# A change to a kernel

A Trainium2 kernel in Tile for eight cores. Each change is traced through the code before it is run; then its result is given, and at the end why.

## The inputs

From the reference program:

~~~python
D_MODEL = 2048
BATCH = 1
SEQ = 256
DEPTH = 1
HEAD_DIM = 128
SB_HEADS = 8
NSA_HEADS = 8
NSA_KV_GROUPS = 2
NSA_HPG = NSA_HEADS // NSA_KV_GROUPS
CMP_BLOCK = 32
CMP_STRIDE = 16
SLC_BLOCK = 64
N_SELECT = 16
WINDOW = 512
Q_BLOCK = 128
SLC_Q_BLOCK = 64
D_FF = 5632
NORM_EPS = 1e-6
NEG_INF = -1e30
FORCED_SCORE = 1e9
IN_SIZES = ([SB_HEADS * HEAD_DIM] * 3 + [NSA_HEADS * HEAD_DIM]
            + [NSA_KV_GROUPS * HEAD_DIM] * 6 + [3 * NSA_HEADS, 2 * D_MODEL])
IN_COLS = sum(IN_SIZES)
kernel_name = "hybrid_stickbreaking_nsa_macaron_block"
_drawn_inputs = setup_float32
def setup_float32(seed: int = 0) -> dict:
    key = jax.random.key(0)
    ks = jax.random.split(key, 22)
    f32 = jnp.float32
    L = DEPTH
    dense = lambda k, shape, fan_in: jax.random.normal(k, shape, f32) * fan_in ** -0.5
    gain = lambda k: 1.0 + 0.02 * jax.random.normal(k, (L, D_MODEL), f32)
    return {
        "x": jax.random.normal(ks[0], (BATCH, SEQ, D_MODEL), f32),
        "ffn1_pre_g": gain(ks[1]),
        "ffn1_w_in": dense(ks[2], (L, D_MODEL, 2 * D_FF), D_MODEL),
        "ffn1_w_out": dense(ks[3], (L, D_FF, D_MODEL), D_FF),
        "ffn1_post_g": gain(ks[4]),
        "mix_pre_g": gain(ks[5]),
        "w_in": dense(ks[6], (L, D_MODEL, IN_COLS), D_MODEL),
        "cmp_pos_k": 0.02 * jax.random.normal(ks[7], (L, CMP_BLOCK, HEAD_DIM), f32),
        "cmp_k_w1": dense(ks[8], (L, CMP_BLOCK * HEAD_DIM, HEAD_DIM), CMP_BLOCK * HEAD_DIM),
        "cmp_k_w2": dense(ks[9], (L, HEAD_DIM, HEAD_DIM), HEAD_DIM),
        "cmp_pos_v": 0.02 * jax.random.normal(ks[10], (L, CMP_BLOCK, HEAD_DIM), f32),
        "cmp_v_w1": dense(ks[11], (L, CMP_BLOCK * HEAD_DIM, HEAD_DIM), CMP_BLOCK * HEAD_DIM),
        "cmp_v_w2": dense(ks[12], (L, HEAD_DIM, HEAD_DIM), HEAD_DIM),
        "w_branch_sb": dense(ks[13], (L, SB_HEADS * HEAD_DIM, D_MODEL), SB_HEADS * HEAD_DIM),
        "w_branch_nsa": dense(ks[14], (L, NSA_HEADS * HEAD_DIM, D_MODEL), NSA_HEADS * HEAD_DIM),
        "w_out": dense(ks[15], (L, D_MODEL, D_MODEL), D_MODEL),
        "mix_post_g": gain(ks[16]),
        "ffn2_pre_g": gain(ks[17]),
        "ffn2_w_in": dense(ks[18], (L, D_MODEL, 2 * D_FF), D_MODEL),
        "ffn2_w_out": dense(ks[19], (L, D_FF, D_MODEL), D_FF),
        "ffn2_post_g": gain(ks[20]),
    }
def setup_float32(seed=0):
    import zlib
    import numpy as np
    out = dict(_drawn_inputs(seed))
    spreads = {}
    factors = {'ffn1_pre_g': 3.527,
     'ffn1_post_g': 5.35,
     'mix_pre_g': 3.046,
     'cmp_pos_k': 28.971,
     'cmp_pos_v': 27.742,
     'mix_post_g': 12.349,
     'ffn2_pre_g': 19.716,
     'ffn2_post_g': 36.948}
    for name, (base, spread) in spreads.items():
        noise = np.random.default_rng([zlib.crc32(name.encode()), seed]).standard_normal(out[name].shape)
        drawn = base * np.exp(spread * noise) if base else spread * noise
        out[name] = __import__('jax').numpy.asarray(drawn.astype(out[name].dtype))
    for name, factor in factors.items():
        out[name] = (out[name] * factor).astype(out[name].dtype)
    return out
def setup_inputs():
    return {k: jnp.asarray(v).astype(jnp.bfloat16) for k, v in setup_float32(0).items()}
~~~

## The kernel

This version passes the check below. Parts that the changes do not touch are left out, as marked.

~~~python
import numpy as np
import ml_dtypes
import concourse.bass as bass
import concourse.tile as tile
from concourse import mybir
bf = mybir.dt.bfloat16
f32 = mybir.dt.float32
A = mybir.AluOpType
AF = mybir.ActivationFunctionType
AX = mybir.AxisListType.X
ET = mybir.EngineType
NB = ml_dtypes.bfloat16
ALL = ("core_a", "core_b", "hbm")
SCALE = 128.0 ** -0.5
NEG = -1e30
EPS = 1e-6
def input_shard_spec():
    c2 = (None, None, ALL)
    c1 = (None, ALL)
    r1 = (None, ALL, None)
    return {
        "ffn2_w_out": c2, "w_branch_sb": c2, "w_branch_nsa": c2, "w_out": c2,
        "ffn1_post_g": c1, "mix_pre_g": c1, "mix_post_g": c1, "ffn2_pre_g": c1, "ffn2_post_g": c1,
        "ffn1_w_out": r1, "cmp_k_w1": r1, "cmp_v_w1": r1, "cmp_pos_k": r1, "cmp_pos_v": r1,
    }
def _common_table():
    i = np.arange(128)
    ident = np.eye(128)
    negtri = -(i[:, None] > i[None, :]).astype(np.float64)
    negones = -np.ones((128, 128))
    past = (i[:, None] < i[None, :]).astype(np.float64)
    negm = np.where(past > 0, 0.0, NEG)
    return np.concatenate([ident, negtri, negones, past, negm], axis=1).astype(NB)
def _sel_table():
    t = np.zeros((128, 4))
    for r in range(8):
        for i, w in enumerate((1.0, 1.0, 2.0, 1.0)):
            t[4 * r + i, i] = w / 2048
    return t.astype(NB)
def _head_table():
    out = np.zeros((8, 128, 336))
    q = np.arange(128)
    for h in range(8):
        s = 2.0 ** -(h + 1)
        out[h, :, 0:128] = -s * (q[:, None] + 128 - q[None, :])
        out[h, :, 128:256] = np.where(q[:, None] >= q[None, :], -s * (q[:, None] - q[None, :]), NEG)
        end = np.arange(15) * 16 + 31
        for half in range(2):
            d = (q + 128 * half)[:, None] - end[None, :]
            out[h, :, 256 + 16 * half: 271 + 16 * half] = np.where(d >= 0, -s * d, NEG)
            for b in range(3):
                out[h, :, 288 + 24 * half + 8 * b + h] = 1.0
        out[h, :31, 288 + h] = 0.0
    return out.astype(NB)
def kernel(tc, ins, outs):
    nc = tc.nc
    with tc.sbuf_pool(name="sb", bufs=1) as sb, tc.psum_pool(name="ps", bufs=1) as pp:
        with tc.manual_schedule(engines={ET.PE, ET.SP, ET.Activation, ET.DVE, ET.Pool}):
            _body(tc, nc, sb, pp, ins, outs)
def _body(tc, nc, sb, pp, ins, outs):
    x_in = ins["x"][0]
    out = outs[0][0]
    V, S, P = nc.vector, nc.scalar, nc.tensor
    common = nc.inline_tensor(_common_table(), "common_tab")
    heads = nc.inline_tensor(_head_table(), "head_tab")
    S.preload_act_table_set("natural_log_exp_and_others")
    names = {}
    def st(shape, dt=f32, name="t", tag="", bufs=None):
        names[name] = names.get(name, 0) + 1
        return sb.tile(shape, dt, name=f"{name}_{names[name]}", tag=tag, bufs=bufs)
    def ps(tag="mm", dt=f32):
        names["ps"] = names.get("ps", 0) + 1
        n = {"mm": 4, "y": 2, "st": 2}[tag]
        return pp.tile([128, 512 if dt == f32 else 1024], dt, name=f"ps_{names['ps']}", tag="p" + tag, bufs=n)
    begun = set()
    def mm(o, l, r, start, stop):
        first = o.tensor.name not in begun
        begun.add(o.tensor.name)
        P.matmul(o, l, r, start=first, stop=stop, skip_group_check=True)
    class Stream:
        def __init__(self, items):
            self.items = items
        def fill(self, n=None):
            n = len(self.items) if n is None else n
            for it in self.items[:n]:
                it()
            self.items = self.items[n:]
    cst = st([128, 640], bf, "cst")
    gst = st([16, 128], bf, "gst")
    nc.scalar.dma_start(out=gst[0:16, :], in_=ins["ffn1_pre_g"][0].rearrange("(k p) -> k p", p=128))
    nc.scalar.dma_start(out=cst[:, 0:128], in_=common[:, 0:128])
    xt = st([128, 2, 2048], bf, "xt", tag="x8")
    for c in range(2):
        for h in range(2):
            nc.sync.dma_start(out=xt[:, h, c * 1024:(c + 1) * 1024],
                              in_=x_in[h * 128:(h + 1) * 128, c * 1024:(c + 1) * 1024])
    zeros = st([128, 512], bf, "zeros")
    def warm_up(n):
        p = ps("st")
        for _ in range(n):
            mm(p[:], zeros[:, 0:128], zeros[:], True, True)
    V.memset(zeros[:], 0.0)
    warm_up(5)
    nc.scalar.dma_start(out=cst[:, 128:640], in_=common[:, 128:640])
    gst2 = st([16, 128], bf, "gst2")
    row = 0
    for nm in ("ffn1_post_g", "mix_pre_g", "mix_post_g", "ffn2_pre_g"):
        nc.scalar.dma_start(out=gst2[row:row + 2, :], in_=ins[nm][0].rearrange("(k p) -> k p", p=128))
        row += 2
    for nm in ("cmp_pos_k", "cmp_pos_v"):
        nc.scalar.dma_start(out=gst2[row:row + 4, :], in_=ins[nm][0])
        row += 4
    pid = nc.sync.partition_id()
    vpid = nc.vector.partition_id()
    ident, negtri, negones = cst[:, 0:128], cst[:, 128:256], cst[:, 256:384]
    past, negm = cst[:, 384:512], cst[:, 512:640]
    eps = st([128, 1], f32, "eps")
    V.memset(eps[:], EPS)
    one = st([128, 1], f32, "one")
    V.memset(one[:], 1.0)
    sel = st([128, 4, 128], f32, "sel")
    selrow = st([128, 4], bf, "selrow")
    nc.scalar.dma_start(out=selrow[:], in_=nc.inline_tensor(_sel_table(), "sel_tab")[:, :])
    ones1f = st([128, 128], f32, "ones1f")
    V.memset(ones1f[:], 1.0)
    h1 = st([128, 16, 256], bf, "h1", tag="h8")
    queue = []
    issued = []
    behind = []
    def load(dst, src):
        d = nc.sync.dma_start(out=dst, in_=src)
        if behind:
            tc.add_manual_dep(d.ins, behind.pop().ins.name,
                              mybir.DependencyInfo(mybir.DependencyClass.Sync, mybir.DependencyReason.DATA),
                              reason="let the exchange go first")
        n = 4
        if len(issued) >= n:
            tc.add_manual_dep(d.ins, issued[-n].ins.name,
                              mybir.DependencyInfo(mybir.DependencyClass.Sync, mybir.DependencyReason.DATA),
                              reason="pace")
        issued.append(d)
        return d
    def load_wi(w_in):
        wa = st([128, 16, 2, 256], bf, "wia", tag="wia")
        v = w_in[0].rearrange("(k p) (t c) -> p k t c", p=128, t=2)
        for k in range(0, 16, 4):
            for t in range(2):
                load(wa[:, k:k + 4, t, :], v[:, k:k + 4, t, bass.ds(pid * 704, 256)])
        return wa
    def load_wb(w_in):
        wb = st([128, 16, 960], bf, "wib", tag="wib")
        v = w_in[0].rearrange("(k p) (t c) -> p k t c", p=128, t=2)
        for k in range(0, 16, 2):
            for t in range(2):
                load(wb[:, k:k + 2, t * 512:t * 512 + 448], v[:, k:k + 2, t, bass.ds(pid * 704 + 256, 448)])
        return wb
    def load_wo(w_out, after):
        behind.append(after)
        wo = st([128, 44, 256], bf, "wo", tag="wo")
        v = w_out[0].rearrange("(r q) c -> q r c", q=704)
        for m in range(5):
            for r in range(0, 8, 4):
                load(wo[:, m * 8 + r:m * 8 + r + 4, :], v[m * 128:(m + 1) * 128, r:r + 4, :])
        v2 = w_out[0].rearrange("(j o q) c -> q j o c", q=704, o=2)
        for o in range(2):
            load(wo[o * 64:(o + 1) * 64, 40:44, :], v2[640:704, :, o, :])
        return wo
    xo = st([128, 2, 256], bf, "xo", tag="kT")
    wa1 = load_wi(ins["ffn1_w_in"])
    nc.sync.dma_start(out=xo[:], in_=x_in.rearrange("(h p) c -> p h c", p=128)[:, :, bass.ds(pid * 256, 256)])
    htab = st([128, 336], bf, "htab")
    nc.sync.dma_start(out=htab[:], in_=heads[bass.ds(pid, 1), :, :].rearrange("o p c -> p (o c)"))
    wb1 = load_wb(ins["ffn1_w_in"])
    wo1 = st([128, 6, 2048], bf, "wo1", tag="wo")
    nc.gpsimd.memset(wo1[64:128, 5, :], 0.0)
    wov1 = ins["ffn1_w_out"][0]
    for c in range(0, 2048, 512):
        load(wo1[:, 0:3, c:c + 512], wov1[0:384, c:c + 512].rearrange("(k p) c -> p k c", p=128))
        load(wo1[:, 3:5, c:c + 512], wov1[384:640, c:c + 512].rearrange("(k p) c -> p k c", p=128))
        load(wo1[0:64, 5, c:c + 512], wov1[640:704, c:c + 512])
    wq = st([128, 16, 4, 128], bf, "wq")
    wt = st([128, 16, 216], bf, "wt")
    mw = ins["w_in"][0].rearrange("(k p) c -> p k c", p=128)
    j = pid & 3
    g = pid // 4
    for k in range(0, 16, 4):
        load(wq[:, k:k + 4, 0, :], mw[:, k:k + 4, bass.ds(pid - pid + 4096 + j * 256 + (j // 3) * 256 + g * 128, 128)])
    for k in range(0, 16, 4):
        load(wt[:, k:k + 4, 0:128], mw[:, k:k + 4, bass.ds(pid * 128 + 2048, 128)])
    load(wt[:, :, 128:192], mw[:, :, bass.ds((j // 2) * 512 + g * 128 + (pid & 1) * 64 + 4864, 64)])
    load(wt[:, :, 192:216], mw[:, :, 5632:5656])
    for i, off in ((1, 3072), (2, 1024), (3, 0)):
        for k in range(0, 16, 4):
            load(wq[:, k:k + 4, i, :], mw[:, k:k + 4, bass.ds(pid * 128 + off, 128)])
    cw1 = st([128, 2, 4, 128], bf, "cw1")
    cw2 = st([128, 2, 128], bf, "cw2")
    for i, nm in enumerate(("k", "v")):
        load(cw1[:, i], ins[f"cmp_{nm}_w1"][0].rearrange("(i d) h -> d i h", d=128))
        load(cw2[:, i], ins[f"cmp_{nm}_w2"][0])
    gpost = st([128, 256], bf, "gpost")
    nc.sync.dma_start(out=gpost[:], in_=ins["ffn2_post_g"][0].partition_broadcast(128))
    act = st([128, 48, 256], bf, "act", tag="act")
    xh1 = st([128, 2, 8, 2, 128], bf, "xh1")
    stats = [st([128, 128], f32, f"stats{i}") for i in range(4)]
    cpart = st([128, 8, 60], f32, "cpart")
    fstat = [st([128, 8, 1], f32, f"fstat{i}") for i in range(2)]
    gv = st([128, 40], f32, "gv")
    p0 = ps("st", bf)
    P.transpose(p0[:, 0:16], gst[:], ident[0:16, 0:16])
    V.tensor_copy(gv[:, 0:16], p0[:, 0:16])
    g1, gp1, gn1, gp2, gn2 = gv[:, 0:16], gv[:, 16:18], gv[:, 18:20], gv[:, 20:22], gv[:, 22:24]
    sq4 = st([128, 2, 2], f32, "sq4")
    junk = st([128, 1024], bf, "junk", tag="junk")
    for c in range(2):
        for h in range(2):
            pt = ps("mm", bf)
            for i in range(8):
                f = c * 8 + i
                P.transpose(pt[:, i * 128:(i + 1) * 128], xt[:, h, f * 128:(f + 1) * 128], ident)
            V.tensor_tensor(h1[:, c * 8:(c + 1) * 8, h * 128:(h + 1) * 128], pt[:].rearrange("p (a b) -> p a b", a=8),
                            g1[:, c * 8:(c + 1) * 8].unsqueeze(2).to_broadcast([128, 8, 128]), op=A.mult)
            S.activation(junk[:], xt[:, h, c * 1024:(c + 1) * 1024], AF.Square, accum_out=sq4[:, c, h:h + 1])
    ssum = st([128, 2], f32, "ssum")
    V.tensor_tensor(ssum[:], sq4[:, 0], sq4[:, 1], op=A.add)
    rst = st([128, 2], f32, "rst")
    S.activation(rst[:], ssum[:], AF.Ln, bias=eps[:], scale=1.0 / 2048)
    S.activation(rst[:], rst[:], AF.Exp, scale=-0.5)
    diag = st([128, 2, 128], f32, "diag", tag="xg", bufs=2)
    for h in range(2):
        V.tensor_scalar(diag[:, h], ident, rst[:, h:h + 1], None, op0=A.mult)
    R1 = st([128, 256], f32, "R1", tag="bt", bufs=2)
    for t in stats:
        V.memset(t[:], 0.0)
    with tc.collective(replica_groups=[list(range(8))],
                       shared_outs=[act[:], xh1[:], cpart[:], *[s[:] for s in stats], *[f[:] for f in fstat]],
                       sems=60) as cc:
        nsem = [0]
        def send(dst, src, pat="R p f -> S p R f"):
            sem = cc.sems[nsem[0]]
            nsem[0] += 1
            inc = cc.remote_dma_broadcast_einops(dst, src, remote_sem=sem, repeat=pat)
            cc.wait_inc(sem, inc, acquire=[dst])
        def scatter(dst, src):
            sem = cc.sems[nsem[0]]
            nsem[0] += 1
            inc = cc.remote_dma_broadcast_einops(dst, src, remote_sem=sem, rearrange="R p S f -> S p R f")
            cc.wait_inc(sem, inc, acquire=[dst])
        def silu_mul(pg, pu, R, o, shape):
            t1 = st(shape, f32, "t1", tag="t1", bufs=2)
            V.tensor_tensor(t1[:], pg, R, op=A.mult)
            tcl = st(shape, f32, "tcl", tag="tcl", bufs=2)
            V.tensor_scalar(tcl[:], t1[:], -40.0, None, op0=A.max)
            S.activation(tcl[:], tcl[:], AF.Exp, scale=-1.0)
            S.activation(tcl[:], tcl[:], AF.Ln, bias=one[:shape[0]])
            S.activation(tcl[:], tcl[:], AF.Exp, scale=-1.0)
            t2 = st(shape, f32, "t2", tag="t2", bufs=2)
            V.tensor_tensor(t2[:], pu, R, op=A.mult)
            V.tensor_tensor(t1[:], t1[:], t2[:], op=A.mult)
            last = lambda: V.tensor_tensor(o, t1[:], tcl[:], op=A.mult)
            return last
        def unit_w(wa, wb, m, k):
            if m < 2:
                return [wa[:, k, t, m * 128:(m + 1) * 128] for t in range(2)]
            if m < 5:
                return [wb[:, k, t * 512 + (m - 2) * 128:t * 512 + (m - 1) * 128] for t in range(2)]
            return [wb[:, k, 384:512]]
        def join_rest(wb, k=0, n=16):
            V.tensor_copy(wb[:, k:k + n, 448:512], wb[:, k:k + n, 896:960])
        def unit_mm(pu, wa, wb, m, rhs, T, ks):
            for k in ks:
                for t, w in enumerate(unit_w(wa, wb, m, k)):
                    mm(pu[:, t * T:(t + 1) * T], w, rhs(k), k == 0, k == 15)
        pending = []
        def flush():
            while pending:
                pending.pop(0)()
        def silu_own(pu, m, hs=(0, 2)):
            a, b = hs[0] * 128, hs[1] * 128
            if m < 5:
                last = silu_mul(pu[:, a:b], pu[:, 256 + a:256 + b], R1[:, a:b], act[:, 40 + m, a:b], [128, b - a])
            else:
                last = silu_mul(pu[0:64, a:b], pu[64:128, a:b], R1[0:64, a:b], act[0:64, 45, a:b], [64, b - a])
            flush()
            pending.append(last)
        def unit_out(pu, m, R, T, off):
            if m < 5:
                a = st([128, T], bf, "au", tag="au", bufs=3)
                last = silu_mul(pu[:, 0:T], pu[:, T:2 * T], R, a[:], [128, T])
                dst = act[:, m * 8:(m + 1) * 8, off:off + T]
            else:
                a = st([64, T], bf, "ar", tag="ar", bufs=2)
                last = silu_mul(pu[0:64, 0:T], pu[64:128, 0:T], R[0:64], a[:], [64, T])
                dst = act[0:64, 40:48, off:off + T]
            flush()
            def done():
                last()
                send(dst, a[:])
            pending.append(done)
        def stack_rem(off, T):
            v = act[:, 40:48, off:off + T].rearrange("p (j o) t -> p o j t", o=2)
            V.tensor_copy(v[64:128, 0], v[0:64, 1])
        def wrow(kk):
            return kk if kk < 40 else 40 + (kk - 40) // 2
        def unit_ks(m):
            return range(m * 8, m * 8 + 8) if m < 5 else range(40, 48, 2)
        gg = st([128, 2, 128], bf, "gg")
        pcs = [st([128, 128], bf, f"pc{h}") for h in range(2)]
        V.memset(act[64:128, 45], 0.0)
        rhs1 = lambda k: h1[:, k, :]
        pu = [ps("y"), ps("y")]
        for k0 in range(0, 16, 4):
            for m in range(2):
                unit_mm(pu[m], wa1, wb1, m, rhs1, 256, range(k0, k0 + 4))
            if k0 == 8:
                pR = ps("st")
                for h in range(2):
                    mm(pR[:, h * 128:(h + 1) * 128], ones1f[:], diag[:, h], True, True)
                S.copy(R1[:], pR[:, 0:256])
        for m in range(2):
            silu_own(pu[m], m)
        flush()
        p0 = ps("st", bf)
        P.transpose(p0[:, 0:16], gst2[:], ident[0:16, 0:16])
        V.tensor_copy(gv[:, 16:32], p0[:, 0:16])
        V.tensor_scalar(gv[:, 16:18], gv[:, 16:18], 0.5, None, op0=A.mult)
        V.tensor_copy(sel[:], selrow[:].unsqueeze(2).to_broadcast([128, 4, 128]))
        po = ps("st", bf)
        for h in range(2):
            for c in range(2):
                P.transpose(po[:, (c * 2 + h) * 128:(c * 2 + h + 1) * 128], xo[:, h, c * 128:(c + 1) * 128], ident)
        xown = st([128, 2, 256], f32, "xown", tag="xres", bufs=2)
        V.tensor_copy(xown[:].rearrange("p a b -> p (a b)"), po[:, 0:512])
        def bc2(ap):
            return ap.unsqueeze(1).to_broadcast([128, 2, 128])
        wcol = st([128, 4, 128], bf, "wcol")
        V.memset(wcol[:], 0.0)
# ... lines 337 to 339 left out
        class Bd:
            def __init__(self, h, sidx, gp, gn, xprev, xdst, xh):
# ... lines 342 to 344 left out
                self.x = xdst[:, :, h * 128:(h + 1) * 128]
                self.xg = st([128, 2, 128], f32, "xg", tag="xg", bufs=2)
                self.xgp = st([128, 2, 128], f32, "xgp", tag="xgp", bufs=2)
                self.xsq = st([128, 2, 128], bf, "xsq", tag="xsq", bufs=2)
                if h == 0:
                    V.tensor_tensor(wcol[:, 0:2, 1:2], gp.unsqueeze(2), gp.unsqueeze(2), op=A.mult)
                for c in range(2):
                    V.tensor_scalar(self.xg[:, c], self.xprev[:, c], gn[:, c:c + 1], None, op0=A.mult)
                    V.tensor_scalar(self.xgp[:, c], self.xprev[:, c], gp[:, c:c + 1], None, op0=A.mult)
                S.activation(self.xsq[:], self.xprev, AF.Square)
            def squares(self, y):
                self.y = y = y[:, 0:256].rearrange("p (c t) -> p c t", c=2)
                self.sq = st([128, 2, 128], bf, "sq", tag="sq", bufs=2)
                S.activation(self.sq[:], y, AF.Square)
                self.xy = st([128, 2, 128], bf, "xy", tag="xy", bufs=2)
                V.tensor_tensor(self.xy[:], y, self.xgp[:], op=A.mult)
            def rows(self):
                p = ps("st")
                for c in range(2):
                    mm(p[:, 0:128], wcol[:, 3], self.xsq[:, c], c == 0, False)
                for c in range(2):
                    mm(p[:, 0:128], wcol[:, c], self.sq[:, c], False, False)
                for c in range(2):
                    mm(p[:, 0:128], wcol[:, 2], self.xy[:, c], False, c == 1)
                r = st([4, 128], f32, "srow", tag="srow", bufs=2)
                V.tensor_copy(r[:], p[0:4, 0:128])
                send(self.s[0:32, :], r[:], "R p f -> S (R p) f")
                self.t = st([128, 2, 128], f32, "bt", tag="bt", bufs=2)
                self.tg = st([128, 2, 128], f32, "btg", tag="btg", bufs=2)
                for c in range(2):
                    V.tensor_scalar(self.tg[:, c], self.y[:, c], self.gp[:, c:c + 1], self.gn[:, c:c + 1], op0=A.mult, op1=A.mult)
                for c in range(2):
                    V.tensor_scalar(self.t[:, c], self.y[:, c], self.gp[:, c:c + 1], None, op0=A.mult)
            def apply(self):
                p1, p = ps("st"), ps("st")
                mm(p1[:, 0:128], sel[:, 0], self.s[:], True, True)
                for i in range(1, 4):
                    mm(p[:, i * 128:(i + 1) * 128], sel[:, i], self.s[:], True, True)
                r = st([128, 128], f32, "br", tag="br", bufs=2)
                S.activation(r[:], p1[:, 0:128], AF.Ln, bias=eps[:])
                S.activation(r[:], r[:], AF.Exp, scale=-0.5)
                V.tensor_tensor(self.tg[:], self.tg[:], bc2(r[:]), op=A.mult)
                xb = st([128, 2, 128], bf, "xb", tag="xb", bufs=2)
                V.tensor_tensor(xb[:], self.tg[:], self.xg[:], op=A.add)
                send(self.xh, xb[:].rearrange("p c t -> p (c t)"))
                self.r, self.p = r, p
            def rnext(self):
                r, p = self.r, self.p
                u = st([128, 128], f32, "bu", tag="bu", bufs=2)
                V.tensor_tensor(u[:], p[:, 128:256], r[:], op=A.mult)
                V.tensor_tensor(u[:], u[:], p[:, 256:384], op=A.add)
                V.tensor_tensor(u[:], u[:], r[:], op=A.mult)
                V.tensor_tensor(u[:], u[:], p[:, 384:512], op=A.add)
                V.tensor_scalar(u[:], u[:], 0.0, None, op0=A.max)
                self.R = st([128, 128], f32, "Rn", tag="Rn", bufs=2)
                S.activation(self.R[:], u[:], AF.Ln, bias=eps[:])
                S.activation(self.R[:], self.R[:], AF.Exp, scale=-0.5)
            def residual(self):
                V.tensor_tensor(self.t[:], self.t[:], bc2(self.r[:]), op=A.mult)
                V.tensor_tensor(self.x, self.t[:], self.xprev, op=A.add)
            def rtok(self):
                Rt = st([128, 1], f32, "Rt", tag="Rt", bufs=2)
                j = st([128, 128], f32, "rj", tag="bu", bufs=2)
                V.scalar_tensor_tensor(j[:], self.R[:], 1.0, ident, op0=A.mult, op1=A.mult, accum_out=Rt[:])
                return Rt
        x1 = st([128, 2, 256], f32, "x1", tag="xres", bufs=2)
        xhf = lambda h: xh1[:, h].rearrange("p r c t -> p r (c t)")
        bdA = Bd(0, 0, gp1, gn1, xown, x1, xhf(0))
        bdB = Bd(1, 1, gp1, gn1, xown, x1, xhf(1))
        V.memset(gg[:], 0.0)
        for t in pcs:
            V.memset(t[:], 0.0)
        pu = {m: ps("mm") for m in (5, 2, 3, 4)}
        for k0 in range(0, 8, 2):
            for m in (2, 3, 4):
                unit_mm(pu[m], wa1, wb1, m, rhs1, 256, (k0, k0 + 1))
        join_rest(wb1)
        def unit_half(m, h):
            a = h * 128
            for k in range(0 if m == 5 else 8, 16):
                for t, w in enumerate(unit_w(wa1, wb1, m, k)):
                    mm(pu[m][:, t * 256 + a:t * 256 + a + 128], w, h1[:, k, a:a + 128], False, False)
            silu_own(pu[m], m, (h, h + 1))
        for m in (2, 5, 3, 4):
            unit_half(m, 0)
        flush()
        yrecv = [act[:, 8 * h:8 * h + 8] for h in range(2)]
        ysend = [act[:, 16 + 8 * h:24 + 8 * h] for h in range(2)]
        def part_mm(bank, h, g, ks):
            out = []
            for k in ks:
                for c in range(4):
                    out.append(lambda k=k, c=c: mm(bank[:, c * 128:(c + 1) * 128], wo1[:, k, g * 512 + c * 128:g * 512 + (c + 1) * 128],
                                                   act[:, 40 + k, h * 128:(h + 1) * 128], False, False))
            return Stream(out)
        def part_out(bank, h, g):
            dst = ysend[h][:, 2 * g:2 * g + 2].rearrange("p s f -> p (s f)")
            (V.tensor_copy if g % 2 else S.copy)(dst, bank[:])
            if g == 3:
                scatter(yrecv[h], ysend[h])
        def part_sum(h):
            y = ps("y")
            for r in range(8):
                mm(y[:, 0:256], ident, yrecv[h][:, r], r == 0, r == 7)
            return y
        ko = (0, 1, 2, 5, 3, 4)
        b0, b1 = ps("y"), ps("y")
# ... lines 452 to 457 left out
        for g in (2, 3):
            bk = ps("y")
            part_mm(bk, 0, g, ko).fill()
            part_out(bk, 0, g)
        for m in (2, 5, 3):
            unit_half(m, 1)
        yA = part_sum(0)
        bdA.squares(yA)
        unit_half(4, 1)
        flush()
        b0, b1 = ps("mm"), ps("mm")
        bdA.rows()
        m = part_mm(b0, 1, 0, ko[:5])
        m.fill()
        m = part_mm(b1, 1, 1, ko[:5])
        part_mm(b0, 1, 0, ko[5:]).fill()
        part_out(b0, 1, 0)
        m.fill()
        part_mm(b1, 1, 1, ko[5:]).fill()
# ... lines 477 to 479 left out
            bk = ps("mm")
# ... lines 481 to 483 left out
        bdA.residual()
        wm = st([128, 16, 2, 256], bf, "wm", tag="wo")
        for b in range(2):
            for k in range(0, 16, 4):
                load(wm[:, k:k + 4, b, :], mw[:, k:k + 4, bass.ds(pid * 256 + 5656 + b * 2048, 256)])
        wbr = st([128, 2, 8, 256], bf, "wbr", tag="x8")
        for b, nm in enumerate(("w_branch_sb", "w_branch_nsa")):
            for k in range(0, 8, 4):
                load(wbr[:, b, k:k + 4], ins[nm][0].rearrange("(k p) c -> p k c", p=128)[:, k:k + 4])
        wov = st([128, 16, 256], bf, "wov", tag="h8")
        for k in range(0, 16, 4):
            load(wov[:, k:k + 4], ins["w_out"][0].rearrange("(k p) c -> p k c", p=128)[:, k:k + 4])
        wb2 = load_wb(ins["ffn2_w_in"])
        wa2 = load_wi(ins["ffn2_w_in"])
# ... lines 498 to 501 left out
        gall = st([128, 2, 3], f32, "gall")
        mg = st([128, 2, 4, 128], f32, "mg", tag="mg")
        Rm = [None, None]
        def xk(h, k):
            return xh1[:, h, k // 2, k % 2, :]
        def feat(pt, i, h):
            return Stream([lambda k=k: mm(pt[:, i * 128:(i + 1) * 128], wq[:, k, i, :], xk(h, k), k == 0, k == 15)
                           for k in range(16)])
        def sigm(dst, l):
            V.tensor_scalar(l, l, -40.0, None, op0=A.max)
            S.activation(l, l, AF.Exp, scale=-1.0)
            S.activation(l, l, AF.Ln, bias=one[:])
            S.activation(dst, l, AF.Exp, scale=-1.0)
# ... lines 515 to 517 left out
        mga = [act[:, 28 + 8 * h:36 + 8 * h, :].rearrange("p r (c t) -> p r c t", c=2) for h in range(2)]
        def tokmaj(h, pt):
            return Stream([lambda k=k: mm(pt[:, 0:216], xk(h, k), wt[:, k, :], k == 0, k == 15) for k in range(16)])
        def kv_out(h, pq, pt, R, Rt):
            kvp = st([128, 192], bf, "kvp", tag="kvp", bufs=2)
            V.tensor_tensor(kvp[:, 0:128], pq[:, 0:128], R[:], op=A.mult)
            V.tensor_scalar(kvp[:, 128:192], pt[:, 128:192], Rt[:], None, op0=A.mult)
            send(kva[h], kvp[:])
            V.tensor_scalar(vsb[:, h], pt[:, 0:128], Rt[:], None, op0=A.mult)
            gl = st([128, 24], f32, "gl", tag="gl", bufs=2)
            V.tensor_scalar(gl[:], pt[:, 192:216], Rt[:], None, op0=A.mult)
            return gl
        def gate_out(h, gl):
            sigm(gl[:], gl[:])
            V.tensor_tensor(gl[:], gl[:], htab[:, 288 + 24 * h:312 + 24 * h], op=A.mult)
            V.tensor_reduce(gall[:, h], gl[:].rearrange("p (b h) -> p b h", b=3), axis=AX, op=A.add)
        def q_out(h, pq, R):
            s = slice(h * 128, (h + 1) * 128)
            V.scalar_tensor_tensor(qs[:, s], pq[:, 384:512], SCALE, R[:], op0=A.mult, op1=A.mult)
            V.tensor_tensor(ks[:, s], pq[:, 256:384], R[:], op=A.mult)
            V.scalar_tensor_tensor(qn[:, s], pq[:, 128:256], SCALE, R[:], op0=A.mult, op1=A.mult)
        def merge_mm(h, pt):
            return Stream([lambda i=i, k=k: mm(pt[:, i * 128:(i + 1) * 128], wm[:, k, i // 2, (i % 2) * 128:(i % 2 + 1) * 128],
                                               xk(h, k), k == 0, k == 15) for i in range(4) for k in range(16)])
        def merge_out(h, pt, R):
            V.tensor_tensor(mg[:, h], pt[:].rearrange("p (i t) -> p i t", i=4),
                            R[:].unsqueeze(1).to_broadcast([128, 4, 128]), op=A.mult)
            sigm(mg[:, h], mg[:, h])
# ... lines 546 to 548 left out
            def __init__(self, h):
                self.h = h
                self.blk = [(h, True)] + ([(0, False)] if h else [])
                self.n = len(self.blk) * 128
            def z(self):
                self.pz = ps("mm")
# ... lines 555 to 562 left out
            def logs(self):
                a = self.a
                V.scalar_tensor_tensor(a[:], self.pz[:, 0:self.n], 0.0, a[:], op0=A.max, op1=A.add)
                self.L = st([128, self.n], bf, "sbl", tag=f"sbl{self.h}")
                V.tensor_tensor(self.L[:, 0:128], a[:, 0:128], past, op=A.mult)
                if self.h:
                    V.tensor_copy(self.L[:, 128:256], a[:, 128:256])
                V.tensor_tensor(self.pz[:, 0:self.n], self.pz[:, 0:self.n], a[:], op=A.subtract)
# ... lines 571 to 580 left out
            def pv(self):
                p = ps("y")
                for i, (kh, _) in enumerate(self.blk):
                    mm(p[:, 0:128], vsb[:, kh], self.w[:, i * 128:(i + 1) * 128], i == 0, i == len(self.blk) - 1)
                V.tensor_copy(osb[:, self.h], p[:, 0:128])
                send(oall[0][self.h], osb[:, self.h])
# ... lines 587 to 589 left out
        def own_kv(h):
            V.tensor_copy(kT[:, :, h * 128:(h + 1) * 128], kva[h][:, bass.ds(vg * 4 + 2, 2), 0:128])
            V.tensor_copy(vT[:, h], kva[h][:, bass.ds(vg * 4, 4), 128:192])
# ... lines 593 to 596 left out
        def gather(h):
            src = kva[h].rearrange("p (g s) f -> p g s f", g=2)
            for s in range(2):
                V.tensor_copy(full[:, s, :, h * 128:(h + 1) * 128], src[:, :, s, 0:128])
        def compress():
            for s in range(2):
                for i in range(4):
                    V.tensor_scalar(blk[:, s, i], full[:, s, :, bass.ds(vpid * 4 + i, 15, 16)],
                                    gv[:, 24 + s * 4 + i:25 + s * 4 + i], None, op0=A.add)
        def compress_mm():
            p = ps("st")
            for s in range(2):
                for i in range(4):
                    mm(p[:, s * 30:(s + 1) * 30], cw1[:, s, i, :], blk[:, s, i].rearrange("p g c -> p (g c)"), i == 0, i == 3)
            c = st([128, 60], f32, "cp")
            V.tensor_copy(c[:], p[:, 0:60])
            send(cpart[:], c[:])
# ... lines 614 to 626 left out
        def compress_w2():
            p = ps("st")
            mm(p[:, 0:15], cw2[:, 0], gg[:, 0, 0:15], True, True)
            mm(p[:, 128:256], gg[:, 1, :], cw2[:, 1], True, True)
            V.tensor_copy(kcT[:, 0:15], p[:, 0:15])
            V.tensor_copy(vc[:], p[:, 128:256])
# ... lines 633 to 645 left out
                p = ps("mm")
# ... lines 647 to 653 left out
            def dmat(self, bs):
                r = st([128, 3], f32, "rr", tag="rr", bufs=2)
                V.reciprocal(r[:, bs], self.sm[:, bs])
                V.tensor_tensor(r[:, bs], r[:, bs], gall[:, self.h, bs], op=A.mult)
                for b in range(bs.start, bs.stop):
                    V.tensor_scalar(self.D[:, b - 1], ident, r[:, b:b + 1], None, op0=A.mult)
            def trans(self):
                p = ps("mm")
                nb = self.h + 1
                for b in range(2):
                    for k in range(nb):
                        i = b * nb + k
                        mm(p[:, i * 128:(i + 1) * 128], self.pr[:, b, k * 128:(k + 1) * 128], self.D[:, b], True, True)
                V.tensor_copy(self.pT[:, 0:2 * nb].rearrange("p a b -> p (a b)"), p[:, 0:256 * nb])
            def pv1(self):
                self.po = ps("y")
                nb = self.h + 1
                for b in range(2):
                    for k in range(nb):
                        mm(self.po[:, 0:128], vT[:, k, 2 * b:2 * b + 2, :].rearrange("p a b -> p (a b)"),
                           self.pT[:, b * nb + k], b == 0 and k == 0, False)
            def pv2(self):
                mm(self.po[:, 0:128], vc[:], pTc[:, self.h * 128:(self.h + 1) * 128], False, True)
                V.tensor_copy(ons[:, self.h], self.po[:, 0:128])
                send(oall[1][self.h], ons[:, self.h])
# ... lines 679 to 683 left out
            p = ps("st")
# ... lines 685 to 694 left out
        def cmp_trans():
            p = ps("st")
            for h in range(2):
                mm(p[:, h * 128:(h + 1) * 128], pcs[h][:], Dc[:, h], True, True)
            V.tensor_copy(pTc[:], p[:, 0:256])
        sA, sB = SB(0), SB(1)
        nA, nB = NSA(0), NSA(1)
        pqA, ptA = ps("mm"), ps("mm")
        feat(pqA, 0, 0).fill()
        tokmaj(0, ptA).fill()
        RA = bdA.R
# ... lines 706 to 722 left out
        pgA = ps("mm")
# ... lines 724 to 738 left out
        pqB, ptB = ps("mm"), ps("mm")
        feat(pqB, 0, 1).fill()
        nA.pv1()
        RB = bdB.R
# ... lines 743 to 753 left out
        pgB = ps("mm")
# ... lines 755 to 784 left out
        pb = [ps("mm"), ps("mm")]
        def branch_mm(b, h):
            for c in range(2):
                i = b * 2 + c
                for k in range(8):
                    mm(pb[h][:, i * 128:(i + 1) * 128], wbr[:, b, k, c * 128:(c + 1) * 128], oall[b][h][:, k], k == 0, k == 7)
        def gated(b, h):
            V.tensor_tensor(mg[:, h, 2 * b:2 * b + 2], mg[:, h, 2 * b:2 * b + 2],
                            pb[h][:, b * 256:(b + 1) * 256].rearrange("p (i t) -> p i t", i=2), op=A.mult)
        def merged(h):
            gated(1, h)
            m = st([128, 256], bf, "mgd", tag="mgd", bufs=2)
            mv = mg[:, h].rearrange("p i t -> p (i t)")
            V.tensor_tensor(m[:], mv[:, 0:256], mv[:, 256:512], op=A.add)
            send(mga[h].rearrange("p r c t -> p r (c t)"), m[:])
        def proj(h):
            y = ps("y")
            for k in range(16):
                for c in range(2):
                    mm(y[:, c * 128:(c + 1) * 128], wov[:, k, c * 128:(c + 1) * 128], mga[h][:, k // 2, k % 2, :], k == 0, k == 15)
            return y
        branch_mm(0, 0)
        branch_mm(0, 1)
# ... lines 808 to 812 left out
        merged(1)
        warm_up(6)
        yA = proj(0)
        bdA.squares(yA)
# ... lines 817 to 822 left out
        def xk2(h):
            return lambda k: xh2[:, h, k // 2, k % 2, :]
        def ffn2_unit(h, m):
            pm = ps("mm")
            unit_mm(pm, wa2, wb2, m, xk2(h), 128, range(16))
            return pm
        join_rest(wb2)
        pm0 = ps("mm")
        warm_up(6)
        unit_mm(pm0, wa2, wb2, 2, xk2(0), 128, range(0, 6))
        bdB.apply()
        wo2 = load_wo(ins["ffn2_w_out"], cc.last_trigger)
        bdB.rnext()
        bdA.residual()
        bdB.residual()
        unit_mm(pm0, wa2, wb2, 2, xk2(0), 128, range(6, 16))
        unit_out(pm0, 2, bdA.R[:], 128, 0)
        for m in (5, 3, 4, 0, 1):
            pm = ffn2_unit(0, m)
            unit_out(pm, m, bdA.R[:], 128, 0)
        RB = bdB.R
        identf = st([128, 128], f32, "identf")
        V.tensor_copy(identf[:], ident)
        gpf = st([128, 256], f32, "gpf", tag="btg", bufs=2)
        V.tensor_scalar(gpf[:], gpost[:], 0.5, None, op0=A.mult)
        xtok = st([128, 2, 256], f32, "xtok", tag="mg")
        for m in (2, 5, 3, 4, 0, 1):
            pm = ffn2_unit(1, m)
            unit_out(pm, m, RB[:], 128, 128)
            if m == 5:
                for h in range(2):
                    p = ps("st")
                    for c in range(2):
                        mm(p[:, c * 128:(c + 1) * 128], x2[:, c, h * 128:(h + 1) * 128], identf[:], True, True)
                    S.copy(xtok[:, h], p[:, 0:256])
        fin = [xh1[:, h].rearrange("p r c t -> p r (c t)") for h in range(2)]
        flush()
        def down2(h):
            y = ps("y")
            ms = (2, 5, 3, 4, 0, 1)
            for m in ms:
                for kk in unit_ks(m):
                    mm(y[:, 0:256], act[:, kk, h * 128:(h + 1) * 128], wo2[:, wrow(kk), :],
                       m == 2 and kk == 16, m == 1 and kk == 15)
            part = st([128, 1], f32, "fpart", tag="fpart", bufs=2)
            fj = st([128, 256], bf, "fj", tag="sq", bufs=2)
            S.activation(fj[:], y[:, 0:256], AF.Square, accum_out=part[:])
            send(fstat[h][:], part[:])
            yg = st([128, 256], f32, "yg", tag="bt", bufs=2)
            V.tensor_tensor(yg[:], y[:, 0:256], gpf[:], op=A.mult)
            return yg
        def finish(h, yg):
            r = st([128, 1], f32, "fr", tag="fr", bufs=2)
            V.tensor_reduce(r[:], fstat[h][:].rearrange("p r o -> p o r"), axis=AX, op=A.add)
            S.activation(r[:], r[:], AF.Ln, bias=eps[:], scale=1.0 / 2048)
            S.activation(r[:], r[:], AF.Exp, scale=-0.5)
            fo = st([128, 256], bf, "fo", tag="fo", bufs=2)
            V.scalar_tensor_tensor(fo[:], yg[:], r[:], xtok[:, h], op0=A.mult, op1=A.add)
            send(fin[h], fo[:])
            nc.sync.dma_start(out=out[h * 128:(h + 1) * 128, :], in_=fin[h].rearrange("p r f -> p (r f)"))
        stack_rem(0, 128)
        yg = down2(0)
# ... lines 885 to 889 left out
~~~

## The check

Each version is built for the chip and then run in the instruction-level simulator with its race detector on. The run must end, and the outputs must be finite and agree with the reference within bounds. A version can fail by a data race, a semaphore race, a deadlock, NaN or inf, wrong values, a read of memory that it has not written, or a refusal by the build. The simulator fills memory that was never written with NaN and refuses most reads of bytes that still belong to an earlier tile. Tile gives a tile its slot at its first write; tiles of one tag take their slots in the order in which the code first writes them, while other ready work may be reordered; a deadlock over slots is found when the kernel is built. The race detector takes semaphore waits and drains, with what follows from them, as order. Queue order serves between TensorE's matmuls and transposes, except in the row-tile case below; on another engine it does not order a compute instruction's write after an earlier compute instruction's read, whatever the distance. It also counts as data races, when nothing orders them, two engines on one PSUM bank and 32-partition quadrant, reads included; two matmuls from different row tiles of one tiling mode into one bank and quadrant; and two Pool instructions in which different Q7 cores both read or both write the same 16 partitions, the cores being counted from each operand's start partition. A wait on an engine's compute instruction covers its earlier compute instructions. Most reads of SBUF or PSUM bytes last written under another tensor's name are refused, padding included.

## Change 1, to the kernel above

~~~diff
--- before.py
+++ after.py
@@ -25,12 +25,11 @@
     }
 def _common_table():
     i = np.arange(128)
-    ident = np.eye(128)
     negtri = -(i[:, None] > i[None, :]).astype(np.float64)
     negones = -np.ones((128, 128))
     past = (i[:, None] < i[None, :]).astype(np.float64)
     negm = np.where(past > 0, 0.0, NEG)
-    return np.concatenate([ident, negtri, negones, past, negm], axis=1).astype(NB)
+    return np.concatenate([negtri, negones, past, negm], axis=1).astype(NB)
 def _sel_table():
     t = np.zeros((128, 4))
     for r in range(8):
@@ -85,23 +84,28 @@
             for it in self.items[:n]:
                 it()
             self.items = self.items[n:]
-    cst = st([128, 640], bf, "cst")
+    from concourse.masks import make_identity
+    identt = st([128, 128], bf, "identt")
+    make_identity(nc, identt[:])
+    ident = identt[:]
+    cst = st([128, 512], bf, "cst")
     gst = st([16, 128], bf, "gst")
+    xt = st([128, 2, 2048], bf, "xt", tag="x8")
+    def load_x(e, c, h):
+        e.dma_start(out=xt[:, h, c * 1024:(c + 1) * 1024], in_=x_in[h * 128:(h + 1) * 128, c * 1024:(c + 1) * 1024])
+    load_x(nc.sync, 0, 0)
+    load_x(nc.sync, 0, 1)
     nc.scalar.dma_start(out=gst[0:16, :], in_=ins["ffn1_pre_g"][0].rearrange("(k p) -> k p", p=128))
-    nc.scalar.dma_start(out=cst[:, 0:128], in_=common[:, 0:128])
-    xt = st([128, 2, 2048], bf, "xt", tag="x8")
-    for c in range(2):
-        for h in range(2):
-            nc.sync.dma_start(out=xt[:, h, c * 1024:(c + 1) * 1024],
-                              in_=x_in[h * 128:(h + 1) * 128, c * 1024:(c + 1) * 1024])
+    load_x(nc.scalar, 1, 0)
+    load_x(nc.scalar, 1, 1)
     zeros = st([128, 512], bf, "zeros")
     def warm_up(n):
         p = ps("st")
         for _ in range(n):
             mm(p[:], zeros[:, 0:128], zeros[:], True, True)
     V.memset(zeros[:], 0.0)
-    warm_up(5)
-    nc.scalar.dma_start(out=cst[:, 128:640], in_=common[:, 128:640])
+    warm_up(6)
+    nc.scalar.dma_start(out=cst[:], in_=common[:, :])
     gst2 = st([16, 128], bf, "gst2")
     row = 0
     for nm in ("ffn1_post_g", "mix_pre_g", "mix_post_g", "ffn2_pre_g"):
@@ -112,8 +116,7 @@
         row += 4
     pid = nc.sync.partition_id()
     vpid = nc.vector.partition_id()
-    ident, negtri, negones = cst[:, 0:128], cst[:, 128:256], cst[:, 256:384]
-    past, negm = cst[:, 384:512], cst[:, 512:640]
+    negtri, negones, past, negm = (cst[:, i * 128:(i + 1) * 128] for i in range(4))
     eps = st([128, 1], f32, "eps")
     V.memset(eps[:], EPS)
     one = st([128, 1], f32, "one")
@@ -124,6 +127,8 @@
     ones1f = st([128, 128], f32, "ones1f")
     V.memset(ones1f[:], 1.0)
     h1 = st([128, 16, 256], bf, "h1", tag="h8")
+    diag = st([128, 2, 128], f32, "diag", tag="xg", bufs=2)
+    R1 = st([128, 256], f32, "R1", tag="bt", bufs=2)
     queue = []
     issued = []
     behind = []
@@ -143,9 +148,9 @@
     def load_wi(w_in):
         wa = st([128, 16, 2, 256], bf, "wia", tag="wia")
         v = w_in[0].rearrange("(k p) (t c) -> p k t c", p=128, t=2)
-        for k in range(0, 16, 4):
+        for k, n in ((0, 2), (2, 2), (4, 4), (8, 4), (12, 4)):
             for t in range(2):
-                load(wa[:, k:k + 4, t, :], v[:, k:k + 4, t, bass.ds(pid * 704, 256)])
+                load(wa[:, k:k + n, t, :], v[:, k:k + n, t, bass.ds(pid * 704, 256)])
         return wa
     def load_wb(w_in):
         wb = st([128, 16, 960], bf, "wib", tag="wib")
@@ -158,12 +163,14 @@
         behind.append(after)
         wo = st([128, 44, 256], bf, "wo", tag="wo")
         v = w_out[0].rearrange("(r q) c -> q r c", q=704)
-        for m in range(5):
-            for r in range(0, 8, 4):
-                load(wo[:, m * 8 + r:m * 8 + r + 4, :], v[m * 128:(m + 1) * 128, r:r + 4, :])
         v2 = w_out[0].rearrange("(j o q) c -> q j o c", q=704, o=2)
-        for o in range(2):
-            load(wo[o * 64:(o + 1) * 64, 40:44, :], v2[640:704, :, o, :])
+        for m in (2, 5, 3, 4, 0, 1):
+            if m < 5:
+                for r in range(0, 8, 4):
+                    load(wo[:, m * 8 + r:m * 8 + r + 4, :], v[m * 128:(m + 1) * 128, r:r + 4, :])
+            else:
+                for o in range(2):
+                    load(wo[o * 64:(o + 1) * 64, 40:44, :], v2[640:704, :, o, :])
         return wo
     xo = st([128, 2, 256], bf, "xo", tag="kT")
     wa1 = load_wi(ins["ffn1_w_in"])
@@ -211,24 +218,28 @@
     g1, gp1, gn1, gp2, gn2 = gv[:, 0:16], gv[:, 16:18], gv[:, 18:20], gv[:, 20:22], gv[:, 22:24]
     sq4 = st([128, 2, 2], f32, "sq4")
     junk = st([128, 1024], bf, "junk", tag="junk")
-    for c in range(2):
-        for h in range(2):
-            pt = ps("mm", bf)
+    junkv = st([128, 1024], bf, "junkv", tag="mg")
+    def x_turn(c, h):
+        pt = ps("mm", bf)
+        for i in range(8):
+            f = c * 8 + i
+            P.transpose(pt[:, i * 128:(i + 1) * 128], xt[:, h, f * 128:(f + 1) * 128], ident)
+        if h == 0:
+            V.tensor_tensor(h1[:, c * 8:(c + 1) * 8, 0:128], pt[:].rearrange("p (a b) -> p a b", a=8),
+                            g1[:, c * 8:(c + 1) * 8].unsqueeze(2).to_broadcast([128, 8, 128]), op=A.mult)
+        else:
             for i in range(8):
                 f = c * 8 + i
-                P.transpose(pt[:, i * 128:(i + 1) * 128], xt[:, h, f * 128:(f + 1) * 128], ident)
-            V.tensor_tensor(h1[:, c * 8:(c + 1) * 8, h * 128:(h + 1) * 128], pt[:].rearrange("p (a b) -> p a b", a=8),
-                            g1[:, c * 8:(c + 1) * 8].unsqueeze(2).to_broadcast([128, 8, 128]), op=A.mult)
-            S.activation(junk[:], xt[:, h, c * 1024:(c + 1) * 1024], AF.Square, accum_out=sq4[:, c, h:h + 1])
-    ssum = st([128, 2], f32, "ssum")
-    V.tensor_tensor(ssum[:], sq4[:, 0], sq4[:, 1], op=A.add)
-    rst = st([128, 2], f32, "rst")
-    S.activation(rst[:], ssum[:], AF.Ln, bias=eps[:], scale=1.0 / 2048)
-    S.activation(rst[:], rst[:], AF.Exp, scale=-0.5)
-    diag = st([128, 2, 128], f32, "diag", tag="xg", bufs=2)
-    for h in range(2):
-        V.tensor_scalar(diag[:, h], ident, rst[:, h:h + 1], None, op0=A.mult)
-    R1 = st([128, 256], f32, "R1", tag="bt", bufs=2)
+                S.activation(h1[:, f, 128:256], pt[:, i * 128:(i + 1) * 128], AF.Copy, scale=g1[:, f:f + 1])
+    def x_squares(c, h):
+        v = xt[:, h, c * 1024:(c + 1) * 1024]
+        if h == 0:
+            V.scalar_tensor_tensor(junkv[:], v, 1.0, v, op0=A.mult, op1=A.mult, accum_out=sq4[:, c, 0:1])
+        else:
+            S.activation(junk[:], v, AF.Square, accum_out=sq4[:, c, 1:2])
+    x_turn(0, 0)
+    x_turn(0, 1)
+    x_turn(1, 0)
     for t in stats:
         V.memset(t[:], 0.0)
     with tc.collective(replica_groups=[list(range(8))],
@@ -245,19 +256,22 @@
             nsem[0] += 1
             inc = cc.remote_dma_broadcast_einops(dst, src, remote_sem=sem, rearrange="R p S f -> S p R f")
             cc.wait_inc(sem, inc, acquire=[dst])
+        def x_rms():
+            ssum = st([128, 2], f32, "ssum")
+            V.tensor_tensor(ssum[:], sq4[:, 0], sq4[:, 1], op=A.add)
+            rst = st([128, 2], f32, "rst")
+            S.activation(rst[:], ssum[:], AF.Ln, bias=eps[:], scale=1.0 / 2048)
+            S.activation(rst[:], rst[:], AF.Exp, scale=-0.5)
+            S.preload_act_table_set("silu_and_others")
+            for h in range(2):
+                V.tensor_scalar(diag[:, h], ident, rst[:, h:h + 1], None, op0=A.mult)
         def silu_mul(pg, pu, R, o, shape):
-            t1 = st(shape, f32, "t1", tag="t1", bufs=2)
+            t1 = st(shape, f32, "t1", tag="t1", bufs=3)
             V.tensor_tensor(t1[:], pg, R, op=A.mult)
-            tcl = st(shape, f32, "tcl", tag="tcl", bufs=2)
-            V.tensor_scalar(tcl[:], t1[:], -40.0, None, op0=A.max)
-            S.activation(tcl[:], tcl[:], AF.Exp, scale=-1.0)
-            S.activation(tcl[:], tcl[:], AF.Ln, bias=one[:shape[0]])
-            S.activation(tcl[:], tcl[:], AF.Exp, scale=-1.0)
-            t2 = st(shape, f32, "t2", tag="t2", bufs=2)
+            S.activation(t1[:], t1[:], AF.Silu)
+            t2 = st(shape, f32, "t2", tag="t2", bufs=3)
             V.tensor_tensor(t2[:], pu, R, op=A.mult)
-            V.tensor_tensor(t1[:], t1[:], t2[:], op=A.mult)
-            last = lambda: V.tensor_tensor(o, t1[:], tcl[:], op=A.mult)
-            return last
+            V.tensor_tensor(o, t1[:], t2[:], op=A.mult)
         def unit_w(wa, wb, m, k):
             if m < 2:
                 return [wa[:, k, t, m * 128:(m + 1) * 128] for t in range(2)]
@@ -270,32 +284,22 @@
             for k in ks:
                 for t, w in enumerate(unit_w(wa, wb, m, k)):
                     mm(pu[:, t * T:(t + 1) * T], w, rhs(k), k == 0, k == 15)
-        pending = []
-        def flush():
-            while pending:
-                pending.pop(0)()
         def silu_own(pu, m, hs=(0, 2)):
             a, b = hs[0] * 128, hs[1] * 128
             if m < 5:
-                last = silu_mul(pu[:, a:b], pu[:, 256 + a:256 + b], R1[:, a:b], act[:, 40 + m, a:b], [128, b - a])
+                silu_mul(pu[:, a:b], pu[:, 256 + a:256 + b], R1[:, a:b], act[:, 40 + m, a:b], [128, b - a])
             else:
-                last = silu_mul(pu[0:64, a:b], pu[64:128, a:b], R1[0:64, a:b], act[0:64, 45, a:b], [64, b - a])
-            flush()
-            pending.append(last)
+                silu_mul(pu[0:64, a:b], pu[64:128, a:b], R1[0:64, a:b], act[0:64, 45, a:b], [64, b - a])
         def unit_out(pu, m, R, T, off):
             if m < 5:
                 a = st([128, T], bf, "au", tag="au", bufs=3)
-                last = silu_mul(pu[:, 0:T], pu[:, T:2 * T], R, a[:], [128, T])
+                silu_mul(pu[:, 0:T], pu[:, T:2 * T], R, a[:], [128, T])
                 dst = act[:, m * 8:(m + 1) * 8, off:off + T]
             else:
                 a = st([64, T], bf, "ar", tag="ar", bufs=2)
-                last = silu_mul(pu[0:64, 0:T], pu[64:128, 0:T], R[0:64], a[:], [64, T])
+                silu_mul(pu[0:64, 0:T], pu[64:128, 0:T], R[0:64], a[:], [64, T])
                 dst = act[0:64, 40:48, off:off + T]
-            flush()
-            def done():
-                last()
-                send(dst, a[:])
-            pending.append(done)
+            send(dst, a[:])
         def stack_rem(off, T):
             v = act[:, 40:48, off:off + T].rearrange("p (j o) t -> p o j t", o=2)
             V.tensor_copy(v[64:128, 0], v[0:64, 1])
@@ -305,20 +309,26 @@
             return range(m * 8, m * 8 + 8) if m < 5 else range(40, 48, 2)
         gg = st([128, 2, 128], bf, "gg")
         pcs = [st([128, 128], bf, f"pc{h}") for h in range(2)]
-        V.memset(act[64:128, 45], 0.0)
         rhs1 = lambda k: h1[:, k, :]
         pu = [ps("y"), ps("y")]
-        for k0 in range(0, 16, 4):
+        for k0 in range(0, 16, 2):
             for m in range(2):
-                unit_mm(pu[m], wa1, wb1, m, rhs1, 256, range(k0, k0 + 4))
-            if k0 == 8:
+                unit_mm(pu[m], wa1, wb1, m, rhs1, 256, (k0, k0 + 1))
+            if k0 == 0:
+                x_squares(0, 1)
+                x_turn(1, 1)
+                for c in range(2):
+                    x_squares(c, 0)
+                x_squares(1, 1)
+                x_rms()
+            if k0 == 12:
                 pR = ps("st")
                 for h in range(2):
                     mm(pR[:, h * 128:(h + 1) * 128], ones1f[:], diag[:, h], True, True)
                 S.copy(R1[:], pR[:, 0:256])
+        V.memset(act[64:128, 45], 0.0)
         for m in range(2):
             silu_own(pu[m], m)
-        flush()
         p0 = ps("st", bf)
         P.transpose(p0[:, 0:16], gst2[:], ident[0:16, 0:16])
         V.tensor_copy(gv[:, 16:32], p0[:, 0:16])
@@ -427,7 +437,6 @@
             silu_own(pu[m], m, (h, h + 1))
         for m in (2, 5, 3, 4):
             unit_half(m, 0)
-        flush()
         yrecv = [act[:, 8 * h:8 * h + 8] for h in range(2)]
         ysend = [act[:, 16 + 8 * h:24 + 8 * h] for h in range(2)]
         def part_mm(bank, h, g, ks):
@@ -464,7 +473,7 @@
         yA = part_sum(0)
         bdA.squares(yA)
         unit_half(4, 1)
-        flush()
+        S.preload_act_table_set("natural_log_exp_and_others")
         b0, b1 = ps("mm"), ps("mm")
         bdA.rows()
         m = part_mm(b0, 1, 0, ko[:5])
@@ -833,6 +842,7 @@
         bdB.apply()
         wo2 = load_wo(ins["ffn2_w_out"], cc.last_trigger)
         bdB.rnext()
+        S.preload_act_table_set("silu_and_others")
         bdA.residual()
         bdB.residual()
         unit_mm(pm0, wa2, wb2, 2, xk2(0), 128, range(6, 16))
@@ -856,7 +866,7 @@
                         mm(p[:, c * 128:(c + 1) * 128], x2[:, c, h * 128:(h + 1) * 128], identf[:], True, True)
                     S.copy(xtok[:, h], p[:, 0:256])
         fin = [xh1[:, h].rearrange("p r c t -> p r (c t)") for h in range(2)]
-        flush()
+        S.preload_act_table_set("natural_log_exp_and_others")
         def down2(h):
             y = ps("y")
             ms = (2, 5, 3, 4, 0, 1)
~~~

### Trace

1. Hunks in diff order.
 - `_common_table` drops `ident`: 512 columns, order negtri, negones, past, negm.
 - `identt` [128,128] bf16 is filled by `make_identity`; `cst` shrinks to 512 columns; two `xt` loads move to the scalar queue; `warm_up(6)`.
 - The `cst` slices are re-indexed; `diag` (tag xg) and `R1` (tag bt) are declared earlier.
 - `load_wi` makes 10 loads instead of 8; `load_wo` goes in order 2,5,3,4,0,1.
 - `x_turn`/`x_squares` split the first norm over DVE and ACT; `junkv` takes tag mg.
 - `x_rms` moves inside the collective; `silu_mul` uses `AF.Silu`; tags t1 and t2 have 3 bufs, tcl is gone.
 - `pending`/`flush` go; `send` follows each unit at once.
 - The first FFN loop steps by 2; the memset of `act[64:128, 45]` moves after it.
 - Four table-set preloads are placed: silu, natural-log, silu, natural-log.

2. Constants. The table has four blocks of 128 and `cst[:, i * 128:(i + 1) * 128] for i in range(4)` unpacks to negtri, negones, past, negm, the same order. `in_=common[:, :]` writes all 512 columns under `cst`. `ident` is `identt[:]`, written whole by `make_identity(nc, identt[:])` ahead of the first reader `P.transpose(p0[:, 0:16], gst[:], ident[0:16, 0:16])`. That writer and PE are on different engines, and Tile makes the wait from the tile access. If the helper uses Pool, each Q7 core keeps to its own 16 partitions of one tile starting at partition 0, so no two cores share partitions. Values 0 and 1 are exact in bf16.

3. `xt` loads. (0,0) and (0,1) go on sync, (1,0) and (1,1) on scalar; the four rectangles cover columns 0–1023 and 1024–2047 of both halves. Each is read only by its own turn and square, so every read has a writer.

4. `load_wi` ranges: (0,2),(2,2),(4,4),(8,4),(12,4) cover k=0..15 once, two t each. The pacing dependency points at `issued[-4]`, always an earlier load on the same SP queue, so no cycle arises from two more entries. `load_wo`: m=2 writes blocks 16–23, m=5 writes 40–43 for both 64-row halves, the rest fill 24–39 and 0–15. All 44 blocks are written; the `behind.pop()` dependency falls on the first load, now m=2. `down2` reads through `wrow`, unchanged.

5. `x_turn` banks. `pt` is 1024 bf16, one 2 KiB bank. Does ACT read block 0 while PE still transposes block 7 of that bank? All eight `P.transpose` lines precede the eight activations, and Tile's same-bank tracking serialises pairs of engines within a PSUM tensor, so activation i=0 waits for the eighth transpose. For h=0 the only reader is DVE, for h=1 the only one is ACT, in separate tiles. The four `pt` tiles take the four mm slots; the next mm tiles (`pu` for 5,2,3,4) are written later and wait for releases by readers that need nothing from them. Each transpose is unit-step, 128 elements, so every pair is an aligned word.

6. Is `AF.Copy` with `scale=g1[:, f:f + 1]` legal? The Trainium skill's ScalarE page gives scale as an immediate or a [128,1] per-partition operand. `g1` is fp32, SBUF, written by `V.tensor_copy(gv[:, 0:16], ...)`. Output `h1[:, f, 128:256]` is SBUF bf16. The value is x times g1, as on the DVE half. The later write of `gv[:, 16:32]` hits other columns.

7. The loop over k0 = 0,2,...,14. At k0=0 the matmuls read `h1[:, 0..1, 0:256]`, written by turns (0,0) and (0,1). After them `x_turn(1,1)` completes c=1, with (1,0) done before. At k0=8 `h1[:, 8]` is the first c=1 read, after both writers in program order. At k0=14, k==15 stops. Each `pu` is new in `begun`, so its first matmul clears the bank, and the t=1 columns then overwrite once and add afterwards. Accumulation is unaffected by the intervening transposes, which go to another bank.

8. Squares. `sq4[:, c, 0]` comes from DVE, `sq4[:, c, 1]` from ACT; all four are issued before `x_rms()` sums `sq4[:, 0]` and `sq4[:, 1]`. The DVE form matches `rtok`'s, mult and mult with an fp32 `accum_out`, giving a sum of squares. Both tensor inputs are the same AP, so they start in the same quadrant and no Vector hang condition arises. `junkv` is 2048 bytes in tag mg; `mg` is 4096, so no growth. First writes go `junkv`, `mg`, `xtok`, and nobody reads `junkv` later. Is there a slot cycle? No: its last use is two early DVE writes.

9. `diag` and `R1`. `diag` is written in `x_rms` and read at k0==12 by `ones1f` matmuls. In tag xg the `Bd` tiles come after it, the second waiting for `diag`'s release by those matmuls, already issued. `R1` is first written by `S.copy(R1[:], pR[:, 0:256])` at k0==12, before `silu_own` reads it, and keeps its first place in tag bt.

10. `silu_mul`. t1 = pg·R; Silu in place; t2 = pu·R; o = t1·t2. Formerly silu came as t1·sigmoid, with a clamp at -40; the same function within rounding. ACT's in-place write waits on DVE, and the final DVE product waits on ACT; Tile supplies both. For m=5, t1 and t2 are [64,...] at partition 0, with `pu[64:128]` the one PSUM input as before. Space: t1 and t2 at three 1 KiB slots equal the former two each of t1, tcl and t2.

11. Tables. ACT runs in written order under manual scheduling. After the silu preload in `x_rms` come Copy, Square and Silu in the printed lines; natural-log is preloaded after `unit_half(4, 1)` and before the next Ln in `apply`. After `bdB.rnext()` silu is set; then Silu and `S.copy` follow until the preload before `down2`, whose `finish` uses Ln and Exp. The skill says a compiler pass puts in a load where one is needed, and a wrong set costs only time then. Whether Square is in the named set is not stated, but that pass covers it.

12. Removed deferral. Every `flush()` printed is removed with its definition; the left-out lines (452–457, 477–483) are not judged. Does a remote write now land too early? `send(dst, a[:])` for m=2 depends on the DVE product, which sits behind `bdB.apply` on DVE; that one needs `self.s` from all cores, thus each core's second-half squares and the `proj(1)` they read. The m=5 destination `act[0:64, 40:48]` overlaps `mga[1]` (36–43), whose reads in `proj` are complete by then. m=3 and m=4 overlap `mga[0]` likewise. Send count is unchanged, one semaphore each, so 60 is not strained. Consumption in `stack_rem(0, 128)` still follows the waits of `wait_inc`. `au` with 3 bufs is freed by completed sends, which need nothing later.

13. Moved memset. `act[64:128, 45]` is written before `part_mm` reads k=5, and `silu_own` writes only `act[0:64, 45]`. Its only neighbours on DVE are disjoint. Closed by `V.memset(act[64:128, 45], 0.0)` standing before any `part_mm`.

14. Weighing. No place led to a fault. The riskiest new access is the ACT read of `pt` in `x_turn` for h=1, closed by all eight transposes standing before the first activation with Tile's bank tracking. Remaining doubt lies in left-out lines and in builder handling of `make_identity` and Silu. The forecast is a pass.

Verdict before the run: it passes the check (chance of passing: 85 in 100).

### Result

The version passed the check.

## Why change 1 passed

A near version deadlocked:

~~~text
concourse.bass_interp.DeadlockException: Deadlock detected!
Tile junkv_1_240 (needed by I-316, InstTensorScalarPtr from kernel.py::236) is waiting for a slot of tag 'act' of pool 'sb' (bufs=1); all of that tag's slots are held by act_1_225.
Tile wm_1_935 (needed by I-936, InstDMACopy from kernel.py::136) is waiting for a slot of tag 'wo' of pool 'sb' (bufs=1); all of that tag's slots are held by wo1_1_179.
If the tiles on a line above must be live at the same time, raise bufs= for their tag or give some of them another tag.
[cut]
~~~

From that version to this one:

~~~diff
--- before.py
+++ after.py
@@ -149,6 +149,7 @@
         wa = st([128, 16, 2, 256], bf, "wia", tag="wia")
         v = w_in[0].rearrange("(k p) (t c) -> p k t c", p=128, t=2)
-        for k in range(0, 16, 2):
-            load(wa[:, k:k + 2], v[:, k:k + 2, :, bass.ds(pid * 704, 256)])
+        for k, n in ((0, 2), (2, 2), (4, 4), (8, 4), (12, 4)):
+            for t in range(2):
+                load(wa[:, k:k + n, t, :], v[:, k:k + n, t, bass.ds(pid * 704, 256)])
         return wa
     def load_wb(w_in):
@@ -218,5 +219,5 @@
     sq4 = st([128, 2, 2], f32, "sq4")
     junk = st([128, 1024], bf, "junk", tag="junk")
-    junkv = st([128, 1024], bf, "junkv", tag="act")
+    junkv = st([128, 1024], bf, "junkv", tag="mg")
     def x_turn(c, h):
         pt = ps("mm", bf)
~~~

The place where this change could most easily have broken is the slot of `junkv`, the new scratch tile that DVE writes in `x_squares(c, 0)`. Here it is `tag="mg"`. By first write that tag holds `junkv`, then `mg`, then `xtok`. Nothing reads `junkv`, and its two writes come during the k0 == 0 trip, so the slot is free before `mg` needs it.

In the near version the same tile had `tag="act"` with one buffer. The message names it: `junkv_1_240` waits for a slot of tag 'act', all held by `act_1_225`. `act` is handed to `tc.collective` in `shared_outs=[act[:], ...]` before `x_squares` runs, and is used through `down2`, so its release lies behind work that itself needs the squares. Likely the collective gives `act` its slot; the message names only the holder. The second line, `wm_1_935` waiting on `wo1_1_179`, likely follows: `part_mm` reads `wo1` and depends on the blocked norm through `R1` and `silu_own`.

The rule, a tile takes its slot at first write and, on a tag with one buffer, same-tag tiles wait for release, comes from the stated check and the message. The `load_wi` split also differs, but touches neither blocked slot; that split with `tag="act"` is not run.

On a chip. No chip run of this version is shown, and a pass in the simulator leaves that open.

The trace in hindsight. Step 8 decided it: it lists the tag's order as `junkv`, `mg`, `xtok` and finds no cycle, the fault the near version had. Step 14 ranks the ACT read of `pt` as riskiest instead, a smaller risk than the slot. The space count of step 10, "equal the former two each of t1, tcl and t2", holds: there are six slots before and after, and the largest tile in them is [128, 256] fp32, 1 KiB per partition. Step 12 rested partly on left-out lines for the remote writes, with `proj(1)` unprinted; step 11 leaned on the back end's pass for table loads. The pass settles the doubt over `make_identity` and Silu for the build and the simulator, not for a chip.

To carry over. When a scratch tile is put on a shared one-buffer tag, list that tag's tiles by first write, counting a buffer given to `shared_outs`, and check that each earlier holder's last use does not depend on the new tile's work.
